# A change to a kernel

A Trainium2 kernel in Tile. Each change is traced through the code before it is run; then its result is given, and at the end why.

## The inputs

From the reference program:

~~~python
D_MODEL = 1024
BATCH = 1
SEQ = 1024
DEPTH = 1
N_MIXERS = 2
N_HYENA_LAYERS = (DEPTH + N_MIXERS - 1) // N_MIXERS
N_NA_LAYERS = DEPTH // N_MIXERS
GRID_W = 64
RMS_EPS = 1e-6
HY_SHORT_CONV = 3
HY_EMB_DIM = 33
HY_N_BANDS = (HY_EMB_DIM - 1) // 2
HY_FILTER_WIDTH = 64
HY_FAST_DECAY_PCT = 0.3
HY_SLOW_DECAY_PCT = 1.5
HY_DECAY_TARGET = 1e-2
NA_HEADS = 16
NA_HEAD_DIM = D_MODEL // NA_HEADS
NA_KH = 8
NA_KW = 16
FFN_HIDDEN = -(-8 * D_MODEL // (3 * 256)) * 256
CTX_LEN = 256
GLA_HEADS = 4
GLA_DK = 128
GLA_DV = 256
GLA_KW = GLA_HEADS * GLA_DK
GLA_VW = GLA_HEADS * GLA_DV
GATE_RANK = 16
GATE_NORM = 16.0
CHUNK = 64
ROPE_BASE = 10000.0
POOL_WINDOWS = (2, 4, 8, 16)
POOL_GROUPS = 4
POOL_W = D_MODEL
POOL_GW = POOL_W // POOL_GROUPS
EPS = 1e-6
IN_SPLITS = (GLA_KW, GLA_KW, GLA_VW, GLA_VW, GATE_RANK, GATE_RANK, POOL_W, POOL_W, D_MODEL, D_MODEL)
D_IN = 2 * GLA_KW + 2 * GLA_VW + 2 * GATE_RANK + 2 * POOL_W + 2 * D_MODEL
_drawn_inputs = setup_inputs
def setup_inputs(seed=0):
    out = dict(first_inputs(seed))
    for name, value in second_inputs(seed + 1).items():
        if name != "x":
            out[name + "_2"] = value
    return out
def setup_inputs(seed=0):
    import zlib
    import numpy as np
    out = dict(_drawn_inputs(seed))
    spreads = {}
    factors = {'norm_mix': 2.866,
     'norm_ffn': 10.955,
     'norm_final': 7.892,
     'hy_b_in': 3.208,
     'hy_conv_b': 3.071,
     'hy_f_b1': 8.0,
     'hy_f_b2': 8.0,
     'hy_f_b3': 8.0,
     'hy_f_freq': 8.0,
     'hy_decay': 3.054,
     'b_mod_2': 4.713,
     'hy_b_out': 8.0,
     'ctx_2': 3.375,
     'gla_norm_g_2': 5.334,
     'pool_scale_2': 5.01}
    for name, (base, spread) in spreads.items():
        noise = np.random.default_rng([zlib.crc32(name.encode()), seed]).standard_normal(out[name].shape)
        drawn = base * np.exp(spread * noise) if base else spread * noise
        out[name] = __import__('jax').numpy.asarray(drawn.astype(out[name].dtype))
    for name, factor in factors.items():
        out[name] = (out[name] * factor).astype(out[name].dtype)
    return out
~~~

## The kernel

This version passes the check below. Parts that the changes do not touch are left out, as marked.

~~~python
import math
from contextlib import ExitStack
import numpy as np
import concourse.bass as bass
import concourse.tile as tile
from concourse import mybir
from concourse._compat import with_exitstack
F32 = mybir.dt.float32
F32R = mybir.dt.float32r
AF = mybir.ActivationFunctionType
ALU = mybir.AluOpType
AX = mybir.AxisListType
PSUM = bass.MemoryType.PSUM
D = 1024
L = 1024
NT = 8
NF = 22
LCTX = 256
RMS_EPS = 1e-6
VECS = (
    ("norm_mix", 8), ("norm_ffn", 8), ("hy_b_in", 24), ("hy_conv_w", 72), ("hy_conv_b", 24),
    ("c_2", 8), ("c_ctx_2", 8), ("b_mod_2", 24), ("norm_g_2", 8), ("b_gate_f_2", 4),
    ("b_gate_b_2", 4), ("gla_norm_g_2", 2), ("pool_scale_2", 8),
)
VOFF = {}
_o = 0
for _n, _c in VECS:
    VOFF[_n] = (_o, _c)
    _o += _c
NVEC = _o
CFG = dict(nst=11, ydir=7, late=9, fh=2, order=("X1", "C0", "S1", "O0", "F0"), nff=(4, 4), nres=(4, 4), wr=2, hy=dict(z=4, x0=2, g=7, f=6), _=0)
LEVELS = (1, 2, 4, 8, 16, 32, 64)
SPEC = (1, 2, 3, 4, 5, 6, 7)
SIGMA = {1: -1.0, 2: -1.0, 4: -1.0, 5: -1.0, 3: 1.0, 6: 1.0, 7: 1.0}
def shape_constants():
    f64, f32 = np.float64, np.float32
    out = {}
    out["ident"] = np.eye(128, dtype=f32)
    b = np.arange(128, dtype=f64)
    j = np.arange(128, dtype=f64)
    fc = np.zeros((128, 25, 128), f64)
    ic = np.zeros((128, 25, 128), f64)
    for i, r in enumerate(SPEC):
        ang = 2.0 * np.pi * np.mod(np.outer(b, 16 * j + r), 2048) / 2048
        fc[:, 3 * i] = np.cos(ang)
        fc[:, 3 * i + 1] = np.sin(ang)
        fc[:, 3 * i + 2] = -np.sin(ang)
        sg = SIGMA[r] * 2.0 / 2048
        ic[:, 3 * i] = -sg * np.sin(ang).T
        ic[:, 3 * i + 1] = 2.0 / 2048 * np.cos(ang).T
        ic[:, 3 * i + 2] = sg * np.sin(ang).T
    h = np.arange(64, dtype=f64)
    a0 = 2.0 * np.pi * np.mod(np.outer(b, 16 * h), 2048) / 2048
# ... lines 54 to 66 left out
    out["ifftc"] = ic.reshape(128, 3200).astype(f32)
    t = np.linspace(0.0, 1.0, L, dtype=f32)[:, None]
    w = (2.0 * math.pi * np.arange(L, dtype=f32)[:, None] / L).astype(f32)
    bands = np.linspace(1e-4, 15, 16, dtype=f32)[None, :]
    feat = np.concatenate([t, np.cos(bands * w), -np.sin(bands * w)], axis=-1).astype(f32)
    back = np.concatenate([np.zeros((1, 33), f32), feat[:0:-1]], axis=0)
# ... lines 73 to 97 left out
        half = 1 << g
# ... lines 99 to 101 left out
    out["cnt"] = np.tile(1.0 / cnt.reshape(1, 64), (128, 1)).astype(f32)
    return out
class K:
    def __init__(s, ctx, tc, a):
        s.tc, s.nc, s.a, s.n, s.wp, s.pctx = tc, tc.nc, a, 0, None, None
        s.cp = ctx.enter_context(tc.tile_pool(name="cp", bufs=1))
        s.mp = ctx.enter_context(tc.tile_pool(name="mp", bufs=1))
        s.pp = ctx.enter_context(tc.tile_pool(name="pp", bufs=2, space=PSUM))
        nc = s.nc
        s.ident = s.const([128, 128], a["ident"])
        s.vec = s.const([128, NVEC], a["vecs"])
        s.ones = s.cp.tile([128, 128], F32, tag="ones", name="ones")
        nc.gpsimd.memset(s.ones, 1.0)
    def nm(s, p):
        s.n += 1
        return f"{p}{s.n}"
    def const(s, shape, src):
        n = s.nm("const")
        t = s.cp.tile(shape, F32, tag=n, name=n)
        s.nc.sync.dma_start(out=t, in_=src)
        return t
    def v(s, name, j=0, n=1):
        o = VOFF[name][0] + j
        return s.vec[:, o:o + n]
    def u(s, dt=F32, tag="y"):
        return s.wp.tile([128, 1024], dt, tag=tag, bufs=s.nu[tag], name=s.nm(tag))
    def half(s, n):
        return s.mp.tile([128, 512], F32R, tag=f"u{n}", bufs=16, name=s.nm("u"))
    def phase(s, **nu):
        if s.wp is not None:
            s.wctx.close()
        s.wctx = ExitStack()
        s.wp = s.wctx.enter_context(s.tc.tile_pool(name=s.nm("wp"), bufs=1))
        s.nu = nu
    def row(s, src, tag):
        t = s.u(tag=tag)
        s.nc.sync.dma_start(out=t, in_=src.broadcast_to((128, D)))
        return t
    def small(s, n=1, tag="sm", bufs=12):
        return s.mp.tile([128, n], F32, tag=tag, bufs=bufs, name=s.nm(tag))
    def ps(s, tag="pa"):
        pool = s.pp if tag == "pa" else s.pb
        return pool.tile([128, 1024], F32, tag=tag, bufs=2, name=s.nm(tag))
    def bank(s, tag):
        return s.pb.tile([128, 512], F32, tag=tag, bufs=2, name=s.nm(tag))
    def psum(s):
        if s.pctx is not None:
            s.pctx.close()
        s.pctx = ExitStack()
        s.pb = s.pctx.enter_context(s.tc.tile_pool(name=s.nm("pb"), bufs=2, space=PSUM))
    def wload(s, src):
        nc = s.nc
        raw = s.mp.tile([128, 1024], F32, tag="wr", bufs=CFG["wr"], name=s.nm("wr"))
        dst = raw if len(src.shape) == 2 else raw.rearrange("p (a b) -> p a b", a=src.shape[1])
        nc.sync.dma_start(out=dst, in_=src)
        h = s.mp.tile([128, 1024], F32R, tag="wh", bufs=2, name=s.nm("wh"))
        l = s.mp.tile([128, 1024], F32R, tag="wl", bufs=2, name=s.nm("wl"))
        nc.scalar.activation(h, raw, AF.Copy)
        nc.vector.tensor_tensor(l, raw, h, op=ALU.subtract)
        return h, l
    def wcols(s, w, c0):
        return s.wload(w[:, c0:c0 + 128].rearrange("(k p) c -> p k c", p=128))
    def split(s, x, tag=None):
        if tag is None:
            parts = []
            for n in range(2):
                h, l = s.half(n), s.half(n)
                xn = x[:, n * 512:n * 512 + 512]
                s.nc.scalar.activation(h, xn, AF.Copy)
                s.nc.vector.tensor_tensor(l, xn, h, op=ALU.subtract)
                parts.append((h, l))
            return [[p[i] for p in parts] for i in range(2)]
        h, l = s.u(F32R, tag), s.u(F32R, tag)
        s.nc.scalar.activation(h, x, AF.Copy)
        s.nc.vector.tensor_tensor(l, x, h, op=ALU.subtract)
        return [(x[:, 0:512], x[:, 512:1024]) for x in (h, l)]
    def mm_t(s, w, X, nk=8):
        nc = s.nc
        ps = s.ps()
        for n in range(2):
            m = slice(n * 512, n * 512 + 512)
            for k in range(nk):
                c = slice(k * 128, k * 128 + 128)
                for wi, xi in ((0, 0), (0, 1), (1, 0)):
                    nc.tensor.matmul(ps[:, m], lhsT=w[wi][:, c], rhs=X[k][xi][n],
                                     start=k == 0 and wi == 0 and xi == 0, stop=k == nk - 1 and wi == 1)
        return ps
    def mm_rows(s, X, W, t, tag="pb"):
        nc = s.nc
        ps = s.ps(tag)
        nk = len(W)
        c = slice(t % 4 * 128, t % 4 * 128 + 128)
        for k in range(nk):
            for xi, wi in ((0, 0), (0, 1), (1, 0)):
                for n in range(2):
                    m = slice(n * 512, n * 512 + 512)
                    nc.tensor.matmul(ps[:, m], lhsT=X[k][xi][t // 4][:, c], rhs=W[k][wi][n],
                                     start=k == 0 and xi == 0 and wi == 0, stop=k == nk - 1 and xi == 1)
        return ps
    def rsqrt(s, ss, n, scale):
        V = s.nc.vector
        tag = f"sm{n}"
        v, r, t = (s.small(n, tag, 6) for _ in range(3))
        i32 = mybir.dt.int32
        V.tensor_scalar(v, ss, scale, RMS_EPS, op0=ALU.mult, op1=ALU.add)
        V.tensor_scalar(t.bitcast(i32), v.bitcast(i32), 1, None, op0=ALU.logical_shift_right)
        V.tensor_scalar(r.bitcast(i32), t.bitcast(i32), -1.0, float(0x5F3759DF), op0=ALU.mult, op1=ALU.add)
        for _ in range(3):
            V.tensor_tensor(t, r, r, op=ALU.mult)
            V.scalar_tensor_tensor(t, t, -0.5, v, op0=ALU.mult, op1=ALU.mult)
            V.scalar_tensor_tensor(r, t, 1.5, r, op0=ALU.add, op1=ALU.mult)
        return r
    def rstd(s, xs, n, junk):
        ss = s.small(len(xs), f"ss{len(xs)}", 3)
        for i, x in enumerate(xs):
            s.nc.scalar.activation(junk[i], x, AF.Square, accum_out=ss[:, i:i + 1])
        return s.rsqrt(ss, len(xs), 1.0 / n)
    def halves(s):
        out = [([], []) for _ in range(8)]
        for n in range(2):
            for x in out:
                for y in x:
                    y.append(s.half(n))
        return out
    def transpose_split(s, xn, out, g, gain, shift=None):
        nc = s.nc
        G = len(xn)
        for k in range(0, 8, 2):
            ps = s.ps()
            for kk in range(2):
                for i in range(G):
                    nc.tensor.transpose(ps[:, kk * 512 + i * 128:kk * 512 + i * 128 + 128],
                                        xn[i][:, (k + kk) * 128:(k + kk) * 128 + 128], s.ident)
            for kk in range(2):
                h, l = (x[g // 4] for x in out[k + kk])
                cols = slice(g % 4 * 128, (g % 4 + G) * 128)
                src = ps[:, kk * 512:kk * 512 + G * 128]
                if shift is None:
                    nc.scalar.activation(h[:, cols], src, AF.Copy, scale=gain(k + kk))
                    nc.vector.scalar_tensor_tensor(l[:, cols], src, gain(k + kk), h[:, cols],
                                                   op0=ALU.mult, op1=ALU.subtract)
                else:
                    f = s.u(tag="w")
                    nc.scalar.activation(f[:, :G * 128], src, AF.Identity, scale=gain(k + kk), bias=shift(k + kk))
                    nc.scalar.activation(h[:, cols], f[:, :G * 128], AF.Copy)
                    nc.vector.tensor_tensor(l[:, cols], f[:, :G * 128], h[:, cols], op=ALU.subtract)
    def norm_t(s, get, gain, tag, groups=(4, 4), inplace=False):
        out = s.halves()
        g = 0
        for G in groups:
            xs = [get(t) for t in range(g, g + G)]
            junk = [s.u(tag=tag) for _ in range(G)]
            r = s.rstd(xs, D, junk)
            xn = xs if inplace else junk
            for i in range(G):
                s.nc.vector.tensor_scalar_mul(xn[i], xs[i], r[:, i:i + 1])
            s.transpose_split(xn, out, g, gain)
            g += G
        return out
    def filter_prelude(s):
        nc, a = s.nc, s.a
        fb = s.cp.tile([128, 3], F32, tag="fb", name="fb")
        fr = s.cp.tile([128, 1], F32, tag="fr", name="fr")
        for i in range(2):
            p = slice(64 * i, 64 * i + 64)
            nc.sync.dma_start(out=fb[p, :], in_=a["filt_b"])
            nc.sync.dma_start(out=fr[p, :], in_=a["hy_f_freq"].rearrange("o c -> c o"))
        frb = s.cp.tile([128, 3], F32, tag="frb", name="frb")
# ... lines 270 to 277 left out
        for i, wn in enumerate(("hy_f_w1", "hy_f_w2", "hy_f_w3")):
            rows = a[wn].shape[1]
            w = s.wp.tile([128, 128], F32, tag="fw", bufs=2, name=s.nm("fw"))
# ... lines 281 to 284 left out
            for n in range(2):
                ps = s.bank("pg")
                m = slice(n * 512, n * 512 + 512)
                nc.tensor.matmul(ps, lhsT=w, rhs=x[:, m], start=True, stop=True)
                nc.vector.tensor_scalar(arg[:, m], ps, fr, frb[:, i:i + 1], op0=ALU.mult, op1=ALU.add)
            nc.vector.tensor_scalar(k, arg, 1.0 / two_pi, magic, op0=ALU.mult, op1=ALU.add)
            nc.vector.tensor_scalar_add(k, k, -magic)
            for c in (c1, c2):
                nc.vector.scalar_tensor_tensor(arg, k, -c, arg, op0=ALU.mult, op1=ALU.add)
            nc.vector.tensor_scalar(arg, arg, pi, -pi, op0=ALU.min, op1=ALU.max)
            x = s.u(tag="f") if i < 2 else s.wp.tile([128, 1024], F32, tag="h3", bufs=1, name="h3")
            nc.scalar.activation(x, arg, AF.Sin)
        s.h3 = x
        s.wfb = []
        for i in range(2):
            t = s.wp.tile([128, 2, 128], F32, tag=f"wfb{i}", bufs=1, name=f"wfb{i}")
            nc.gpsimd.memset(t, 0.0)
            s.wfb.append(t)
        s.negt = s.wp.tile([128, 16], F32, tag="negt", bufs=1, name="negt")
        nc.sync.dma_start(out=s.negt, in_=a["negt"])
    def filter_taps(s, cg, tag="g"):
# ... lines 306 to 308 left out
        ab = s.wp.tile([128, 256], F32, tag="ab", bufs=1, name=s.nm("ab"))
        wf = s.wfb[cg % 2]
        dab = s.wp.tile([128, 2, 128], F32, tag="dab", bufs=2, name=s.nm("dab"))
# ... lines 312 to 333 left out
        ps = s.bank("pg")
# ... lines 335 to 340 left out
        sk = s.wp.tile([1, 128], F32, tag="sk", bufs=1, name=s.nm("sk"))
# ... lines 342 to 345 left out
    def radix_fwd(s, E_t, O_t, tag):
        nc = s.nc
        V = nc.vector
        k, c, t = math.sqrt(0.5), math.cos(math.pi / 8), math.tan(math.pi / 8)
        E, O = (x.rearrange("p (a c) -> p a c", a=8) for x in (E_t, O_t))
# ... lines 351 to 356 left out
        def tt(o, x, y, op):
            V.tensor_tensor(o, x, y, op=op)
        def stt(o, x, sc, y, op=ALU.add):
            V.scalar_tensor_tensor(o, x, sc, y, op0=ALU.mult, op1=op)
        A, S = ALU.add, ALU.subtract
# ... lines 362 to 393 left out
        ps = s.bank(tag).rearrange("p (r z c) -> p r z c", r=2, z=2)
# ... lines 395 to 409 left out
    def spectrum_g(s, g, tag="g"):
        nc = s.nc
        e = s.u(tag=tag)
        nc.vector.tensor_tensor(e, g[0], g[1], op=ALU.add)
        nc.vector.tensor_tensor(g[1], g[0], g[1], op=ALU.subtract)
        ys = s.radix_fwd(e, g[1], tag)
        out = [s.u(tag=tag) for _ in range(2)]
        for quarter in range(4):
            ps = s.dft_fwd(ys[quarter // 2], quarter, "pg")
            o = (quarter % 2) * 512
            nc.scalar.activation(out[quarter // 2][:, o:o + 512].rearrange("p (r z c) -> p r z c", r=2, z=2), ps, AF.Copy)
        return out
    def fft_conv(s, st, G):
        nc = s.nc
        V = nc.vector
        A, S = ALU.add, ALU.subtract
        ys = s.radix_fwd(st, st, "f")
        vt = [s.u(tag="f") for _ in range(2)]
        def half_tile():
            return s.wp.tile([128, 512], F32, tag="fh", bufs=CFG["fh"], name=s.nm("fh"))
        for quarter in range(4):
            X = s.dft_fwd(ys[quarter // 2], quarter, "pb")
# ... lines 432 to 456 left out
        def tt(o, x, y, op):
            V.tensor_tensor(o, x, y, op=op)
        def stt(o, x, sc, y, op=ALU.add):
            V.scalar_tensor_tensor(o, x, sc, y, op0=ALU.mult, op1=op)
# ... lines 461 to 463 left out
        P, M, R, T = w[:, 0:2], w[:, 2:4], w[:, 4:6], w[:, 6:8]
# ... lines 465 to 501 left out
    def short_conv(s, ps, m, tag):
        nc = s.nc
        t1 = s.u(tag=tag)
        w0, w1, w2 = (s.v("hy_conv_w", i * 24 + m) for i in range(3))
        nc.scalar.activation(t1, ps, AF.Identity, scale=w1, bias=s.cbias[:, m:m + 1])
        nc.vector.scalar_tensor_tensor(t1[:, 1:1024], ps[:, 0:1023], w0, t1[:, 1:1024], op0=ALU.mult, op1=ALU.add)
        nc.vector.scalar_tensor_tensor(t1[:, 0:1023], ps[:, 1:1024], w2, t1[:, 0:1023], op0=ALU.mult, op1=ALU.add)
        nc.vector.tensor_tensor(t1[:, 0:1024:1023], t1[:, 0:1024:1023], s.cfix[:, m], op=ALU.subtract)
        return t1
    def hyena(s):
# ... lines 512 to 515 left out
        def get(t):
            xt = s.u(tag="g" if t < 7 else "x0")
            nc.sync.dma_start(out=xt, in_=x[t * 128:t * 128 + 128, :])
            return xt
        HT = s.norm_t(get, lambda k: s.v("norm_mix", k), "z", inplace=True)
        s.cbias = s.wp.tile([128, 24], F32, bufs=1, tag="cbias", name="cbias")
        s.cfix = s.wp.tile([128, 24, 2], F32, bufs=1, tag="cfix", name="cfix")
        w = [s.v("hy_conv_w", i * 24, 24) for i in range(3)]
        b = s.v("hy_b_in", 0, 24)
        V = nc.vector
        V.tensor_tensor(s.cbias, w[0], w[1], op=ALU.add)
        V.tensor_tensor(s.cbias, s.cbias, w[2], op=ALU.add)
        V.tensor_tensor(s.cbias, s.cbias, b, op=ALU.mult)
# ... lines 529 to 533 left out
        def xv(cg):
            zz = {}
            for grp in (1, 2):
                m = grp * 8 + cg
                zz[grp] = s.short_conv(s.mm_t(s.wcols(w_in, m * 128), HT), m, "z")
            nc.gpsimd.tensor_tensor(zz[1], zz[1], zz[2], op=ALU.mult)
            ps = s.ps()
            for i in range(8):
                nc.tensor.transpose(ps[:, i * 128:i * 128 + 128], zz[1][:, i * 128:i * 128 + 128], s.ident)
            st = s.u(tag="z")
            nc.scalar.activation(st, ps, AF.Copy)
            return st
        def x0(cg):
            return s.short_conv(s.mm_t(s.wcols(w_in, cg * 128), HT), cg, "x0")
        def spec(cg):
            g, inv = s.filter_taps(cg)
            return s.spectrum_g(g), inv
        def conv(cg, st, G):
            return s.fft_conv(st, G)
        def fin(cg, y, inv, x0):
            yo = s.u(tag="f")
            nc.vector.scalar_tensor_tensor(yo, y, inv, x0, op0=ALU.mult, op1=ALU.mult)
            if cg < CFG["ydir"]:
                nc.gpsimd.dma_start(out=yT[cg * 128:cg * 128 + 128, :], in_=yo)
            else:
                Y[cg] = s.split(yo)
        s.filter_prelude()
        st = {0: xv(0)}
        fct = s.wp.tile([128, 3200], F32, tag="fc", bufs=1, name="fc")
# ... lines 563 to 565 left out
        s.ic = s.wp.tile([128, 3200], F32, tag="ic", bufs=1, name="ic")
        nc.sync.dma_start(out=s.ic, in_=a["ifftc"])
        ys, xs0, invs, Y = {}, {}, {}, {}
        seq = [(op[0], cg + int(op[1:])) for cg in range(8) for op in CFG["order"] if 0 <= cg + int(op[1:]) < 8]
        late = [e for e in seq if e[0] in "OF" and CFG["late"] <= e[1] < 7]
        seq = [e for e in seq if e not in late]
        i = seq.index(("C", 7)) + 1
        seq[i:i] = late
        if True:
            for what, c in seq:
                if what == "X" and c > 0:
                    st[c] = xv(c)
                elif what == "S" and c > 0:
                    sp[c] = spec(c)
                elif what == "C":
                    G, invs[c] = sp.pop(c)
                    ys[c] = conv(c, st.pop(c), G)
                elif what == "O":
                    xs0[c] = x0(c)
                elif what == "F":
                    fin(c, ys.pop(c), invs.pop(c), xs0.pop(c))
        for k in range(CFG["ydir"]):
            Y[k] = s.load_split(yT[k * 128:k * 128 + 128, :])
        return [Y[k] for k in range(8)]
    def load_split(s, src, tag=None, raw=None):
        nc = s.nc
        raw = s.u(tag=raw) if raw else s.mp.tile([128, 1024], F32, tag="wr", bufs=CFG["wr"], name=s.nm("wr"))
        nc.sync.dma_start(out=raw, in_=src)
        return s.split(raw, tag)
    def hyena_out(s, Y):
        nc, a = s.nc, s.a
        s.phase(x=8, y=9, w=4, c=8)
        s.psum()
        w = a["hy_w_out"][0]
        W = [s.load_split(w[k * 128:k * 128 + 128, :], "yyyycwwc"[k]) for k in range(8)]
        x = a["x"][0]
        bout = s.row(a["hy_b_out"][0:1, :], "c")
        X = []
        for t in range(8):
            xt = s.u(tag="x")
            nc.sync.dma_start(out=xt, in_=x[t * 128:t * 128 + 128, :])
            nc.gpsimd.tensor_tensor(xt, xt, bout, op=ALU.add)
            X.append(xt)
        for t in range(8):
            ps = s.mm_rows(Y, W, t, "pa" if t in (0, 1, 4, 5) else "pb")
            nc.vector.tensor_tensor(X[t], ps, X[t], op=ALU.add)
        return X
    def ffn(s, X, extra):
        nc, a = s.nc, s.a
        HT = s.norm_t(lambda t: X[t], lambda k: s.v("norm_ffn", k), "c", CFG["nff"])
        wg, wu, wd = a["ffn_w_gate"][0], a["ffn_w_up"][0], a["ffn_w_down"][0]
        def down(fs, A):
            W = [s.load_split(wd[f * 128:f * 128 + 128, :], "w") for f in fs]
            for t in range(8):
                ps = s.mm_rows(A, W, t)
                nc.vector.tensor_tensor(X[t], ps, X[t], op=ALU.add)
        prev = None
        for f0 in range(0, NF, 2):
            A = []
            for f in (f0, f0 + 1):
                pg = s.mm_t(s.wcols(wg, f * 128), HT)
                sg = s.u(tag="y")
                nc.scalar.activation(sg, pg, AF.Silu)
                pu = s.mm_t(s.wcols(wu, f * 128), HT)
                nc.vector.tensor_tensor(sg, pu, sg, op=ALU.mult)
                A.append(s.split(sg, "y"))
                if f == f0 and extra:
                    extra.pop(0)()
            if prev:
                down(*prev)
            if extra:
                extra.pop(0)()
            prev = (f0, f0 + 1), A
        down(*prev)
        return X
    def modulation(s, j, part):
        nc, a = s.nc, s.a
        V = nc.vector
        if j == 0 and part == 0:
            s.cs = s.cp.tile([128, 2, 8], F32, tag="cs", name="cs")
            for i, n in enumerate(("c_2", "c_ctx_2")):
                nc.scalar.activation(s.cs[:, i], s.v(n, 0, 8), AF.Silu)
            s.shift = s.cp.tile([128, 24, 2], F32, tag="mod", name="mod")
        if part == 0:
            s.macc = [s.u(tag="c") for _ in range(2)]
        mod, acc = s.shift, s.macc
        for k in range(4 * part, 4 * part + 4):
            raw = s.u(tag="c")
            nc.gpsimd.dma_start(out=raw, in_=a["w_mod_2"][0][k * 128:k * 128 + 128, j * D:j * D + D])
            for i in range(2):
                c = s.cs[:, i, k:k + 1]
                if k == 0:
                    V.tensor_scalar_mul(acc[i], raw, c)
                else:
                    V.scalar_tensor_tensor(acc[i], raw, c, acc[i], op0=ALU.mult, op1=ALU.add)
        if part == 0:
            return
        ps = s.ps()
        for i in range(2):
            for m in range(8):
                o = 16 * i + 2 * m
                nc.tensor.matmul(ps[:, o:o + 2], lhsT=acc[i][:, m * 128:m * 128 + 128], rhs=s.ones[:, 0:2], start=True, stop=True)
            V.tensor_tensor(mod[:, 8 * j:8 * j + 8, i], ps[:, 16 * i:16 * i + 16:2], s.v("b_mod_2", 8 * j, 8), op=ALU.add)
        if j == 1:
            s.gain = s.cp.tile([128, 8, 2], F32, tag="gain", name="gain")
            for i in range(2):
                V.scalar_tensor_tensor(s.gain[:, :, i], mod[:, 8:16, i], 1.0, s.v("norm_g_2", 0, 8),
                                       op0=ALU.add, op1=ALU.mult)
        if j == 2:
            s.gate_row = s.tc.dram_tile([1, D], F32, name="gate_row")
            nc.gpsimd.dma_start(out=s.gate_row[0].rearrange("(k p) -> p k", p=128), in_=mod[:, 16:24, 0])
    def gate_weights(s, tag):
        nc, a = s.nc, s.a
        t = s.u(tag=tag)
        nc.gpsimd.memset(t, 0.0)
        for i, d in enumerate("fb"):
            c = slice(512 * i, 512 * i + 512)
            nc.sync.dma_start(out=t[16 * i:16 * i + 16, c], in_=a[f"w_gate_up_{d}_2"][0])
            nc.sync.dma_start(out=t[32:33, c], in_=a[f"b_gate_{d}_2"][0:1])
        return t[:, 0:512], t[:, 512:1024]
    def lowrank(s, n):
        nc = s.nc
        raw = s.mp.tile([128, 1024], F32, tag="wr", bufs=CFG["wr"], name=s.nm("wr"))
        nc.gpsimd.memset(raw, 0.0)
        nc.sync.dma_start(out=raw.rearrange("p (k c) -> p k c", k=8)[:, :, 0:32],
                          in_=s.a["w_in_2"][0][:, 3072:3104].rearrange("(k p) c -> p k c", p=128))
        h = s.mp.tile([128, 1024], F32R, tag="wh", bufs=2, name=s.nm("wh"))
        l = s.mp.tile([128, 1024], F32R, tag="wl", bufs=2, name=s.nm("wl"))
        nc.scalar.activation(h, raw, AF.Copy)
        nc.vector.tensor_tensor(l, raw, h, op=ALU.subtract)
        return h, l
    def log_decay(s, ps, la, t):
        nc = s.nc
        nc.scalar.activation(t, ps, AF.Abs)
        nc.vector.tensor_scalar_min(la, ps, 0.0)
        nc.scalar.activation(t, t, AF.Exp, scale=-1.0)
        nc.scalar.activation(t, t, AF.Ln, bias=1.0)
        nc.vector.tensor_tensor(la, la, t, op=ALU.subtract)
    def context(s):
# ... lines 705 to 707 left out
        def x(k, i):
            return H[k // 4][i][k % 4 // 2][:, (k % 2) * 256:(k % 2) * 256 + 256]
# ... lines 710 to 744 left out
        def decays(i):
            ps = s.ps()
            la, tmp = s.u(tag="c"), s.u(tag="c")
            for t in range(2):
                nc.tensor.matmul(ps[:, t * 512:t * 512 + 512], lhsT=d["lr"][:, t * 128:t * 128 + 128], rhs=d["wup"][i], start=True, stop=True)
            s.log_decay(ps, la, tmp)
            pr = s.ps()
            for t in range(2):
                o = pr[:, t * 512:t * 512 + 512]
                far = t == (0 if i == 0 else 1)
                nc.tensor.matmul(o, lhsT=d["tri"][i], rhs=la[:, t * 512:t * 512 + 512], start=True, stop=not far)
                if far:
                    nc.tensor.matmul(o, lhsT=s.ones, rhs=la[:, (1 - t) * 512:(1 - t) * 512 + 512], start=False, stop=True)
            nc.scalar.activation(tmp, pr, AF.Exp, scale=1.0 / 16)
            decay.append(tmp)
        def project(g):
            ps = s.ps("pb")
            for q in range(4):
                W = s.wload(w[q * 256:q * 256 + 256, 512 + g * 512:1024 + g * 512].rearrange("(k p) c -> p k c", p=128))
                for t in range(2):
                    for kk in range(2):
                        k = 2 * q + kk
                        for xi, wi in ((0, 0), (1, 0), (0, 1)):
                            nc.tensor.matmul(ps[:, t * 512:t * 512 + 512], lhsT=x(k, xi)[:, t * 128:t * 128 + 128],
                                             rhs=W[wi][:, kk * 512:kk * 512 + 512],
                                             start=k == 0 and xi == 0 and wi == 0, stop=k == 7 and wi == 1)
            if g == 0:
                for i in range(2):
                    nc.vector.tensor_tensor(decay[i], ps, decay[i], op=ALU.mult)
            else:
                v = s.u(tag="c")
                nc.scalar.activation(v, ps, AF.Copy)
                kv.append(v)
        def states():
            s.ctx_states = s.tc.dram_tile([4, 2, 128, 256], F32, name="ctx_states")
            for i in range(2):
                ps = s.ps("pb")
                for h in range(4):
                    o = ps[:, h * 256:h * 256 + 256]
                    for t in range(2):
                        nc.tensor.matmul(o, lhsT=decay[i][:, t * 512 + h * 128:t * 512 + h * 128 + 128],
                                         rhs=kv[h // 2][:, t * 512 + (h % 2) * 256:t * 512 + (h % 2) * 256 + 256],
                                         start=t == 0, stop=t == 1)
                st = s.u(tag="c")
                nc.scalar.activation(st, ps, AF.Copy)
                nc.gpsimd.dma_start(out=s.ctx_states.rearrange("h i p c -> i p h c")[i],
                                    in_=st.rearrange("p (h c) -> p h c", h=4))
        return [inputs, gates, lambda: decays(0), lambda: decays(1), lambda: project(0), lambda: project(1),
                lambda: project(2), states]
    def residual_norm(s, X, steps):
        nc, a = s.nc, s.a
        V = nc.vector
        row = s.row(a["norm_final"].rearrange("(o d) -> o d", o=1), "w")
        s.x2 = s.tc.dram_tile([L, D], F32, name="x2")
        out = s.halves()
        g = 0
        for G in CFG["nres"]:
            ss = s.small(2 * G, f"rs{G}", 2)
            ys, junk = [], [s.u(tag="y") for _ in range(G)]
            for i in range(G):
                y = s.u(tag="y")
                x = X[g + i]
                nc.scalar.activation(junk[i], x, AF.Square, accum_out=ss[:, i:i + 1])
                V.tensor_tensor(y, x, row, op=ALU.mult)
                nc.scalar.activation(junk[i], y, AF.Square, accum_out=ss[:, G + i:G + i + 1])
                ys.append(y)
            r1 = s.rsqrt(ss[:, 0:G], G, 1.0 / D)
            q = s.small(G, f"q{G}", 4)
            V.tensor_tensor(q, r1, r1, op=ALU.mult)
            V.tensor_tensor(q, q, ss[:, G:2 * G], op=ALU.mult)
            r2 = s.rsqrt(q, G, 1.0 / D)
            V.tensor_tensor(r2, r2, r1, op=ALU.mult)
            for i in range(G):
                V.tensor_scalar_mul(junk[i], ys[i], r2[:, i:i + 1])
            s.transpose_split(junk, out, g, lambda k: s.gain[:, k, 0:1], lambda k: s.shift[:, k, 0:1])
            for i in range(G):
                V.tensor_scalar_mul(ys[i], ys[i], r1[:, i:i + 1])
                nc.gpsimd.dma_start(out=s.x2[(g + i) * 128:(g + i) * 128 + 128, :], in_=ys[i])
            g += G
            n = len(steps) if g == 8 else 1
            for _ in range(min(n, len(steps))):
                steps.pop(0)()
        return out
    def gla_setup(s, HT):
        nc, a = s.nc, s.a
        s.phase(la=2, rr=2, qk=2, v=2, lv=4, a=1, S=4, o=2, z=2, fl=2, wu=1)
        c = {}
        rope = s.wp.tile([128, 2048], F32, tag="rope", bufs=1, name="rope")
        nc.sync.dma_start(out=rope, in_=a["rope"])
        s.cos, s.sin = rope[:, 0:1024], rope[:, 1024:2048]
        s.swap = s.wp.tile([128, 128], F32, tag="swap", bufs=1, name="swap")
        nc.sync.dma_start(out=s.swap, in_=a["swap"])
        mf = s.u(tag="fl")
        nc.sync.dma_start(out=mf[:, 0:896], in_=a["masks"])
        s.mask = s.wp.tile([128, 7, 128], mybir.dt.uint32, tag="mask", bufs=1, name="mask")
        nc.vector.tensor_copy(s.mask.rearrange("p l i -> p (l i)"), mf[:, 0:896])
        s.wup = s.gate_weights("wu")
        ps = s.mm_t(s.lowrank(1024), HT)
        s.lr = s.wp.tile([128, 1024], F32, tag="lr", bufs=1, name="lr")
        nc.scalar.activation(s.lr, ps, AF.Copy)
        nc.gpsimd.memset(s.lr[32:33], 1.0)
        s.a_spill = s.tc.dram_tile([D, L], F32, name="a_spill")
    def gla_head(s, HT, h):
        nc, a = s.nc, s.a
        V, G = nc.vector, nc.gpsimd
        w = a["w_in_2"][0]
        A, S, MU = ALU.add, ALU.subtract, ALU.mult
        F = []
        for i in range(2):
            ps = s.ps()
            for n in range(2):
                nc.tensor.matmul(ps[:, n * 512:n * 512 + 512], lhsT=s.wup[i][:, h * 128:h * 128 + 128],
                                 rhs=s.lr[:, n * 512:n * 512 + 512], start=True, stop=True)
            la = s.u(tag="la")
            s.log_decay(ps, la, s.u(tag="lv"))
            F.append(la)
        qk = []
        for i in range(2):
            ps = s.mm_t(s.wcols(w, i * 512 + h * 128), HT)
            raw = s.u(tag="lv")
            nc.scalar.activation(raw, ps, AF.Copy, scale=128 ** -0.5 if i == 0 else 1.0)
            pr = s.ps("pb")
            for n in range(2):
                nc.tensor.matmul(pr[:, n * 512:n * 512 + 512], lhsT=s.swap, rhs=raw[:, n * 512:n * 512 + 512], start=True, stop=True)
            t = s.u(tag="qk")
            V.tensor_tensor(t, pr, s.sin, op=MU)
            G.tensor_tensor(raw, raw, s.cos, op=MU)
            V.tensor_tensor(t, t, raw, op=A)
            qk.append(t)
        q, k = qk
        W = [s.wload(w[j * 512:j * 512 + 512, 1024 + h * 256:1280 + h * 256].rearrange("(k p) c -> p k c", p=128))
             for j in range(2)]
        vs = []
        for g in range(2):
            ps = s.ps()
            for t in range(4):
                o = ps[:, t * 256:t * 256 + 256]
                for kk in range(8):
                    for xi, wi in ((0, 0), (0, 1), (1, 0)):
                        nc.tensor.matmul(o, lhsT=HT[kk][xi][g][:, t * 128:t * 128 + 128],
                                         rhs=W[kk // 4][wi][:, (kk % 4) * 256:(kk % 4) * 256 + 256],
                                         start=kk == 0 and xi == 0 and wi == 0, stop=kk == 7 and xi == 1)
            v = s.u(tag="v")
            nc.scalar.activation(v, ps, AF.Copy)
            vs.append(v)
        def vt(c, lo, n):
            o = (c % 4) * 256 + lo
            return vs[c // 4][:, o:o + n]
        At = s.u(tag="a")
        ps = s.ps("pb")
        for c in range(8):
            m = slice(c * 128, c * 128 + 128)
            nc.tensor.matmul(ps[:, m], lhsT=k[:, m], rhs=q[:, m], start=True, stop=True)
        nc.scalar.activation(At, ps, AF.Copy, scale=2.0)
        R = [s.u(tag="rr"), s.u(tag="rr")]
        for r in R:
            G.memset(r, 0.0)
        SC = 1.0 / 16
        for li, b in enumerate(LEVELS):
            nb = 512 // b
            def blk(x):
                return x.rearrange("p (n z b) -> p n z b", z=2, b=b)
            Ff, Fb, Rf, Rb = blk(F[0]), blk(F[1]), blk(R[0]), blk(R[1])
            Q = s.u(tag="lv")
# ... lines 909 to 911 left out
            if b > 1:
                Kt = s.u(tag="lv")
                nc.scalar.activation(blk(Kt)[:, :, 0], Rf[:, :, 0], AF.Exp, scale=SC)
                nc.scalar.activation(blk(Kt)[:, :, 1], Rb[:, :, 1], AF.Exp, scale=SC)
                V.tensor_tensor(Kt, Kt, k, op=MU)
            else:
                Kt = k
            ps = s.ps("pb")
            for c in range(8):
                m = slice(c * 128, c * 128 + 128)
                nc.tensor.matmul(ps[:, m], lhsT=Kt[:, m], rhs=Q[:, m], start=True, stop=True)
            V.copy_predicated(At.rearrange("p (c i) -> p c i", c=8),
                              s.mask[:, li:li + 1, :].broadcast_to((128, 8, 128)),
                              ps.rearrange("p (c i) -> p c i", c=8))
            def tot(x, z, j):
                return x[:, :, z, j:j + 1].broadcast_to((128, nb, b))
# ... lines 928 to 939 left out
            ps = s.ps("pb")
# ... lines 941 to 945 left out
            def sv(c):
                return st[c // 4][:, (c % 4) * 256:(c % 4) * 256 + 256]
# ... lines 948 to 950 left out
                ps = s.ps("pb")
# ... lines 952 to 970 left out
        O = []
        for e in range(2):
            ps = s.ps("pb")
# ... lines 974 to 982 left out
        ps = s.ps("pb")
# ... lines 984 to 996 left out
        rb = s.ps("pb")
# ... lines 998 to 1000 left out
        for e in range(2):
# ... lines 1002 to 1008 left out
            nc.gpsimd.dma_start(out=s.a_spill[r0:r0 + 128, :], in_=z)
    def fill(s, HT, ms, dst):
        nc = s.nc
        for m in ms:
            ps = s.mm_t(s.wcols(s.a["w_in_2"][0], 3104 + m * 128), HT)
            t = s.u(tag="fl")
            nc.scalar.activation(t, ps, AF.Copy)
            nc.scalar.dma_start(out=dst[m * 128:m * 128 + 128, :], in_=t)
    def mixer(s, HT):
        nc, a = s.nc, s.a
        V, G = nc.vector, nc.gpsimd
        A, S, MU = ALU.add, ALU.subtract, ALU.mult
        s.gla_setup(HT)
        late = s.tc.dram_tile([4 * D, L], F32, name="late")
# ... lines 1023 to 1026 left out
        def ld(src):
            t = s.u(tag="ld")
            nc.sync.dma_start(out=t, in_=src)
            return t
        def lt(j, m):
            r = j * D + m * 128
            return ld(late[r:r + 128, :])
        AT = [s.load_split(s.a_spill[k * 128:k * 128 + 128, :], "b", "ld") for k in range(8)]
        ma = s.tc.dram_tile([D, L], F32, name="ma")
        def branch_a(m):
            ps = s.mm_t(s.wcols(a["w_branch_a_2"][0], m * 128), AT)
            g = lt(2, m)
            nc.scalar.activation(g, g, AF.Sigmoid)
            V.tensor_tensor(g, ps, g, op=MU)
            nc.gpsimd.dma_start(out=ma[m * 128:m * 128 + 128, :], in_=g)
        cnt = s.wp.tile([128, 4, 2, 8], F32, tag="cnt", bufs=1, name="cnt")
        nc.sync.dma_start(out=cnt.rearrange("p g z t -> p (g z t)"), in_=a["cnt"])
        BT = []
        for g in range(4):
            half = 1 << g
            dT = []
            for e in range(2):
                r = (2 * g + e) * 128
                up = s.wp.tile([128, 1040], F32, tag="up", bufs=2, name=s.nm("up"))
# ... lines 1051 to 1054 left out
                for j in range(g + 1):
                    st = 1 << j
                    o = s.wp.tile([128, 1040], F32, tag="win", bufs=2, name=s.nm("win"))
# ... lines 1058 to 1063 left out
                for z, c0 in ((0, 0), (1, 1024 - half)):
                    tmp = s.small(8, "pe", 4)
                    V.tensor_tensor(tmp[:, 0:half], win[:, c0:c0 + half], cnt[:, g, z, 0:half], op=MU)
                    V.tensor_tensor(d[:, c0:c0 + half], tmp[:, 0:half], u[:, c0:c0 + half], op=S)
                dT.append(s.split(d, "t"))
                branch_a(2 * g + e)
            raw = s.u(tag="ld")
            nc.sync.dma_start(out=raw[:, 0:512].rearrange("p (k c) -> p k c", k=2),
                              in_=a["w_pool_2"][0, g].rearrange("(k p) c -> p k c", p=128))
            wh = s.mp.tile([128, 1024], F32R, tag="wh", bufs=2, name=s.nm("wh"))
            wl = s.mp.tile([128, 1024], F32R, tag="wl", bufs=2, name=s.nm("wl"))
            nc.scalar.activation(wh[:, 0:512], raw[:, 0:512], AF.Copy)
            V.tensor_tensor(wl[:, 0:512], raw[:, 0:512], wh[:, 0:512], op=S)
            for e in range(2):
                m = 2 * g + e
                ps = s.ps()
                for kk in range(2):
                    c = slice(kk * 256 + e * 128, kk * 256 + e * 128 + 128)
                    for wi, xi in ((0, 0), (0, 1), (1, 0)):
                        for n in range(2):
                            o = slice(n * 512, n * 512 + 512)
                            nc.tensor.matmul(ps[:, o], lhsT=(wh, wl)[wi][:, c], rhs=dT[kk][xi][n],
                                             start=kk == 0 and wi == 0 and xi == 0, stop=kk == 1 and wi == 1)
                z = lt(1, m)
                nc.scalar.activation(z, z, AF.Silu)
                V.scalar_tensor_tensor(z, ps, s.v("pool_scale_2", m), z, op0=MU, op1=MU)
                BT.append(s.split(z))
        M = []
        for m in range(8):
            ps = s.mm_t(s.wcols(a["w_branch_b_2"][0], m * 128), BT)
            g = lt(3, m)
            nc.scalar.activation(g, g, AF.Sigmoid)
            V.tensor_tensor(g, ps, g, op=MU)
            x = ld(ma[m * 128:m * 128 + 128, :])
            G.tensor_tensor(g, g, x, op=A)
            M.append(s.split(g, "b"))
        W = [s.load_split(a["w_out_2"][0][k * 128:k * 128 + 128, :], None, "ld") for k in range(8)]
        gate = s.u(tag="t")
# ... lines 1102 to 1108 left out
            V.tensor_tensor(y, ps, gate, op=MU)
            V.tensor_tensor(y, y, x, op=A)
            r = s.rstd([y], D, [x])
            V.scalar_tensor_tensor(y, y, r, fin, op0=MU, op1=MU)
            nc.sync.dma_start(out=a["out"][t * 128:t * 128 + 128, :], in_=y)
    def forward(s):
        yT = s.hyena()
        X = s.hyena_out(yT)
        steps = [lambda i=i: s.modulation(i // 2, i % 2) for i in range(6)] + s.context()
        s.ffn(X, steps[:CFG["nst"]])
        s.mixer(s.residual_norm(X, steps[CFG["nst"]:]))
@with_exitstack
def kernel_body(ctx: ExitStack, tc: tile.TileContext, a: dict):
    s = K(ctx, tc, a)
    s.forward()
    s.wctx.close()
    s.pctx.close()
_INS = [
    "x", "norm_final", "hy_w_in", "hy_f_w1", "hy_f_w2", "hy_f_w3", "hy_f_freq", "hy_f_wout", "hy_decay",
    "hy_skip", "hy_w_out", "hy_b_out", "ffn_w_gate", "ffn_w_up", "ffn_w_down", "ctx_2", "w_mod_2", "w_in_2",
    "w_gate_up_f_2", "b_gate_f_2", "w_gate_up_b_2", "b_gate_b_2", "w_pool_2", "w_branch_a_2", "w_branch_b_2",
    "w_out_2", "final_norm_g_2",
]
def kernel(**inputs):
# ... lines 1133 to 1142 left out
    for name, arr in host.items():
        arrays[f"in_{name}_dram"] = arr
        aps[name] = nc.dram_tensor(f"in_{name}_dram", arr.shape, mybir.dt.from_np(arr.dtype), kind="ExternalInput").ap()
    out = nc.dram_tensor("out_0_dram", (1, L, D), F32, kind="ExternalOutput").ap()
# ... lines 1147 to 1152 left out
~~~

## The check

Each version is built for the chip and then run in the instruction-level simulator with its race detector on. The run must end, and the outputs must be finite and agree with the reference within bounds. A version can fail by a data race, a semaphore race, a deadlock, NaN or inf, wrong values, a read of memory that it has not written, or a refusal by the build. The simulator fills memory that was never written with NaN and refuses most reads of bytes that still belong to an earlier tile. Tile gives a tile its slot at its first write; tiles of one tag take their slots in the order in which the code first writes them, while other ready work may be reordered; a deadlock over slots is found when the kernel is built. The race detector takes semaphore waits and drains, with what follows from them, as order. Queue order serves between TensorE's matmuls and transposes, except in the row-tile case below; on another engine it does not order a compute instruction's write after an earlier compute instruction's read, whatever the distance. It also counts as data races, when nothing orders them, two engines on one PSUM bank and 32-partition quadrant, reads included; two matmuls from different row tiles of one tiling mode into one bank and quadrant; and two Pool instructions in which different Q7 cores both read or both write the same 16 partitions, the cores being counted from each operand's start partition. A wait on an engine's compute instruction covers its earlier compute instructions. Most reads of SBUF or PSUM bytes last written under another tensor's name are refused, padding included.

## Change 1, to the kernel above

~~~diff
--- before.py
+++ after.py
@@ -28,7 +28,7 @@
     VOFF[_n] = (_o, _c)
     _o += _c
 NVEC = _o
-CFG = dict(nst=11, ydir=7, late=9, fh=2, order=("X1", "C0", "S1", "O0", "F0"), nff=(4, 4), nres=(4, 4), wr=2, hy=dict(z=4, x0=2, g=7, f=6), _=0)
+CFG = dict(nst=9, nst2=10, ydir=7, late=9, fh=2, order=("X1", "C0", "S1", "O0", "F0"), nff=(4, 4), nres=(4, 4), wr=2, hy=dict(z=4, x0=2, g=7, f=6), _=0)
 LEVELS = (1, 2, 4, 8, 16, 32, 64)
 SPEC = (1, 2, 3, 4, 5, 6, 7)
 SIGMA = {1: -1.0, 2: -1.0, 4: -1.0, 5: -1.0, 3: 1.0, 6: 1.0, 7: 1.0}
@@ -175,10 +175,10 @@
         s.nc.scalar.activation(h, x, AF.Copy)
         s.nc.vector.tensor_tensor(l, x, h, op=ALU.subtract)
         return [(x[:, 0:512], x[:, 512:1024]) for x in (h, l)]
-    def mm_t(s, w, X, nk=8):
-        nc = s.nc
-        ps = s.ps()
-        for n in range(2):
+    def mm_t(s, w, X, nk=8, halves=(0, 1), ps=None):
+        nc = s.nc
+        ps = ps or s.ps()
+        for n in halves:
             m = slice(n * 512, n * 512 + 512)
             for k in range(nk):
                 c = slice(k * 128, k * 128 + 128)
@@ -216,13 +216,10 @@
         for i, x in enumerate(xs):
             s.nc.scalar.activation(junk[i], x, AF.Square, accum_out=ss[:, i:i + 1])
         return s.rsqrt(ss, len(xs), 1.0 / n)
-    def halves(s):
-        out = [([], []) for _ in range(8)]
-        for n in range(2):
-            for x in out:
-                for y in x:
-                    y.append(s.half(n))
-        return out
+    def halves(s, out, n):
+        for x in out:
+            for y in x:
+                y.append(s.half(n))
     def transpose_split(s, xn, out, g, gain, shift=None):
         nc = s.nc
         G = len(xn)
@@ -246,7 +243,9 @@
                     nc.scalar.activation(h[:, cols], f[:, :G * 128], AF.Copy)
                     nc.vector.tensor_tensor(l[:, cols], f[:, :G * 128], h[:, cols], op=ALU.subtract)
     def norm_t(s, get, gain, tag, groups=(4, 4), inplace=False):
-        out = s.halves()
+        out = [([], []) for _ in range(8)]
+        for n in range(2):
+            s.halves(out, n)
         g = 0
         for G in groups:
             xs = [get(t) for t in range(g, g + G)]
@@ -610,17 +609,18 @@
             ps = s.mm_rows(Y, W, t, "pa" if t in (0, 1, 4, 5) else "pb")
             nc.vector.tensor_tensor(X[t], ps, X[t], op=ALU.add)
         return X
-    def ffn(s, X, extra):
+    def ffn(s, X, steps, after):
         nc, a = s.nc, s.a
         HT = s.norm_t(lambda t: X[t], lambda k: s.v("norm_ffn", k), "c", CFG["nff"])
         wg, wu, wd = a["ffn_w_gate"][0], a["ffn_w_up"][0], a["ffn_w_down"][0]
-        def down(fs, A):
-            W = [s.load_split(wd[f * 128:f * 128 + 128, :], "w") for f in fs]
-            for t in range(8):
+        def weights(fs):
+            return [s.load_split(wd[f * 128:f * 128 + 128, :], "w") for f in fs]
+        def down(A, W, ts=range(8)):
+            for t in ts:
                 ps = s.mm_rows(A, W, t)
                 nc.vector.tensor_tensor(X[t], ps, X[t], op=ALU.add)
         prev = None
-        for f0 in range(0, NF, 2):
+        for f0 in range(0, NF - 2, 2):
             A = []
             for f in (f0, f0 + 1):
                 pg = s.mm_t(s.wcols(wg, f * 128), HT)
@@ -629,15 +629,34 @@
                 pu = s.mm_t(s.wcols(wu, f * 128), HT)
                 nc.vector.tensor_tensor(sg, pu, sg, op=ALU.mult)
                 A.append(s.split(sg, "y"))
-                if f == f0 and extra:
-                    extra.pop(0)()
+                if f == f0 and steps:
+                    steps.pop(0)()
             if prev:
-                down(*prev)
-            if extra:
-                extra.pop(0)()
+                down(prev[1], weights(prev[0]))
+            if steps:
+                steps.pop(0)()
             prev = (f0, f0 + 1), A
-        down(*prev)
-        return X
+        down(prev[1], weights(prev[0]))
+        fs = NF - 2, NF - 1
+        A = [[[None, None], [None, None]] for _ in fs]
+        W = None
+        for n in range(2):
+            m = slice(n * 512, n * 512 + 512)
+            for i, f in enumerate(fs):
+                pg = s.mm_t(s.wcols(wg, f * 128), HT, halves=(n,))
+                y = s.u(tag="y")
+                sg = y[:, 0:512]
+                nc.scalar.activation(sg, pg[:, m], AF.Silu)
+                pu = s.mm_t(s.wcols(wu, f * 128), HT, halves=(n,))
+                nc.vector.tensor_tensor(sg, pu[:, m], sg, op=ALU.mult)
+                hl = s.u(F32R, "y")
+                h, l = hl[:, 0:512], hl[:, 512:1024]
+                nc.scalar.activation(h, sg, AF.Copy)
+                nc.vector.tensor_tensor(l, sg, h, op=ALU.subtract)
+                A[i][0][n], A[i][1][n] = h, l
+            W = W or weights(fs)
+            down(A, W, range(4 * n, 4 * n + 4))
+            after(n)
     def modulation(s, j, part):
         nc, a = s.nc, s.a
         V = nc.vector
@@ -791,23 +810,22 @@
                                     in_=st.rearrange("p (h c) -> p h c", h=4))
         return [inputs, gates, lambda: decays(0), lambda: decays(1), lambda: project(0), lambda: project(1),
                 lambda: project(2), states]
-    def residual_norm(s, X, steps):
+    def residual_norm(s, X):
         nc, a = s.nc, s.a
         V = nc.vector
-        row = s.row(a["norm_final"].rearrange("(o d) -> o d", o=1), "w")
         s.x2 = s.tc.dram_tile([L, D], F32, name="x2")
-        out = s.halves()
-        g = 0
-        for G in CFG["nres"]:
+        out = [([], []) for _ in range(8)]
+        G = 4
+        def step(n):
+            g = n * G
+            s.halves(out, n)
+            row = s.row(a["norm_final"].rearrange("(o d) -> o d", o=1), "w")
             ss = s.small(2 * G, f"rs{G}", 2)
-            ys, junk = [], [s.u(tag="y") for _ in range(G)]
-            for i in range(G):
-                y = s.u(tag="y")
-                x = X[g + i]
+            ys, junk = X[g:g + G], [s.u(tag="y") for _ in range(G)]
+            for i, x in enumerate(ys):
                 nc.scalar.activation(junk[i], x, AF.Square, accum_out=ss[:, i:i + 1])
-                V.tensor_tensor(y, x, row, op=ALU.mult)
-                nc.scalar.activation(junk[i], y, AF.Square, accum_out=ss[:, G + i:G + i + 1])
-                ys.append(y)
+                V.tensor_tensor(x, x, row, op=ALU.mult)
+                nc.scalar.activation(junk[i], x, AF.Square, accum_out=ss[:, G + i:G + i + 1])
             r1 = s.rsqrt(ss[:, 0:G], G, 1.0 / D)
             q = s.small(G, f"q{G}", 4)
             V.tensor_tensor(q, r1, r1, op=ALU.mult)
@@ -820,11 +838,7 @@
             for i in range(G):
                 V.tensor_scalar_mul(ys[i], ys[i], r1[:, i:i + 1])
                 nc.gpsimd.dma_start(out=s.x2[(g + i) * 128:(g + i) * 128 + 128, :], in_=ys[i])
-            g += G
-            n = len(steps) if g == 8 else 1
-            for _ in range(min(n, len(steps))):
-                steps.pop(0)()
-        return out
+        return out, step
     def gla_setup(s, HT):
         nc, a = s.nc, s.a
         s.phase(la=2, rr=2, qk=2, v=2, lv=4, a=1, S=4, o=2, z=2, fl=2, wu=1)
@@ -849,15 +863,6 @@
         V, G = nc.vector, nc.gpsimd
         w = a["w_in_2"][0]
         A, S, MU = ALU.add, ALU.subtract, ALU.mult
-        F = []
-        for i in range(2):
-            ps = s.ps()
-            for n in range(2):
-                nc.tensor.matmul(ps[:, n * 512:n * 512 + 512], lhsT=s.wup[i][:, h * 128:h * 128 + 128],
-                                 rhs=s.lr[:, n * 512:n * 512 + 512], start=True, stop=True)
-            la = s.u(tag="la")
-            s.log_decay(ps, la, s.u(tag="lv"))
-            F.append(la)
         qk = []
         for i in range(2):
             ps = s.mm_t(s.wcols(w, i * 512 + h * 128), HT)
@@ -872,6 +877,15 @@
             V.tensor_tensor(t, t, raw, op=A)
             qk.append(t)
         q, k = qk
+        F = []
+        for i in range(2):
+            ps = s.ps("pb")
+            for n in range(2):
+                nc.tensor.matmul(ps[:, n * 512:n * 512 + 512], lhsT=s.wup[i][:, h * 128:h * 128 + 128],
+                                 rhs=s.lr[:, n * 512:n * 512 + 512], start=True, stop=True)
+            la = s.u(tag="la")
+            s.log_decay(ps, la, s.u(tag="lv"))
+            F.append(la)
         W = [s.wload(w[j * 512:j * 512 + 512, 1024 + h * 256:1280 + h * 256].rearrange("(k p) c -> p k c", p=128))
              for j in range(2)]
         vs = []
@@ -1115,8 +1129,13 @@
         yT = s.hyena()
         X = s.hyena_out(yT)
         steps = [lambda i=i: s.modulation(i // 2, i % 2) for i in range(6)] + s.context()
-        s.ffn(X, steps[:CFG["nst"]])
-        s.mixer(s.residual_norm(X, steps[CFG["nst"]:]))
+        HT, norm = s.residual_norm(X)
+        def after(n):
+            norm(n)
+            for step in steps[CFG["nst"]:CFG["nst2"]] if n == 0 else steps[CFG["nst2"]:]:
+                step()
+        s.ffn(X, steps[:CFG["nst"]], after)
+        s.mixer(HT)
 @with_exitstack
 def kernel_body(ctx: ExitStack, tc: tile.TileContext, a: dict):
     s = K(ctx, tc, a)
~~~

### Trace

1. Diff by hunk.
 - CFG: `nst` 11 to 9, new `nst2=10`; these index the step list.
 - `mm_t`: takes `halves` and `ps`; touches PSUM tag `pa`.
 - `halves(out, n)`: makes 16 tiles of tag `u{n}` per call. `norm_t` calls it for both n.
 - `ffn`: the loop stops at NF-2; the last pair runs per half n, with `y` tiles, `W` of tag `w`, partial `down`, then `after(n)`.
 - `residual_norm`: returns `out, step`; the row (tag `w`) and junk (tag `y`) are made per step, and X is scaled in place.
 - `gla_head`: the F block moves after q/k, PSUM tag `pb`.
 - `forward`: steps split 9 / 1 / rest.

2. Step list. Six modulation steps plus eight context steps give 14. `steps[:9]` holds modulation 0..5, inputs, gates, decays(0). The loop `range(0, NF - 2, 2)` has ten trips with up to two pops each, so nine are spent by the fifth trip. `steps[9:10]` is decays(1) after n=0; `steps[10:]` is project(0..2) and states after n=1. The order is the same as before. `s.gain` and `s.shift` are written by modulation j=0..2, and the lambdas in `step` read them only later. Bodies of inputs and gates are left out; nothing is assumed of them.

3. `mm_t` with `halves=(n,)`. Only columns n*512.. of the `pa` tile are written, and the readers take `pg[:, m]` and `pu[:, m]` with the same m. `start` is true at k=0, wi=0, xi=0 of that half, which is one 2 KiB bank of its own. Does any reader touch the unwritten half? No: `AF.Silu` and the multiply both use m.

4. Half tiles. The ffn HT fills u0 with 16 and u1 with 16 tiles. In `step(0)`, `s.halves(out, 0)` needs 16 new u0 slots. The last readers of the old u0 are the n=0 `mm_t` calls for f=20 and 21, both before `after(0)`. u1 is read again at n=1 and renewed only in `step(1)`. In `transpose_split`, `x[g // 4]` is index 0 for g=0 and index 1 for g=4, each appended by then. This order holds.

5. `y` slots, 9 by `s.phase(x=8, y=9, w=4, c=8)`. At n=0 the pair takes sg, hl, sg, hl: 4. `junk` of step(0) takes 4, and n=1 takes 4 more. The n=0 four are released after `down(A, W, range(0, 4))`, since t//4 = 0 there. Junk 4 plus n=1's 4 is 8, within 9, so `y` by itself does not block.

6. `w` slots, 4. Per `load_split(..., "w")`, `split` makes `h, l = s.u(F32R, tag), s.u(F32R, tag)`: two tiles per f. `W = W or weights(fs)` at n=0 loads f=20 and f=21, so 4 tiles fill all 4 slots. The earlier pair's four are free by then, since `down(prev[1], weights(prev[0]))` is complete in code before.
 When is W released? `W or ...` keeps the list, and at n=1 `down(A, W, range(4, 8))` reads all four again. A release follows all accessors of a tile, so none of the four slots frees before the n=1 matmuls.

7. Between these two uses stands `after(0)`, which calls `norm(0)`, and there `row = s.row(a["norm_final"]..., "w")` asks for a fifth `w` tile. Its DMA is its first write and must wait for a W slot, that is, for the n=1 `down`.
 Could n=1 go ahead while the row waits? The scheduler may reorder other ready work, so this is not yet a deadlock. The n=1 chain has to be followed.

8. The n=1 `down` needs A[i][..][1], which needs pg and pu from `mm_t(..., halves=(1,))`, each a new tile of tag `pa` from `s.ps()`. Tiles of one tag are first written in code order. Before them in code, `step(0)` calls `transpose_split`, which makes four `pa` tiles (k = 0, 2, 4, 6), and decays(1) makes two more. So the n=1 pg cannot be first written before step(0)'s transposes have written theirs.

9. What do those transposes need? Their input is `junk[i]` after `V.tensor_scalar_mul(junk[i], ys[i], r2[...])`. r2 comes from q, which multiplies by `ss[:, G:2 * G]`; that sum is written by Square of x after `V.tensor_tensor(x, x, row, op=ALU.mult)`. So they need row.
 The cycle closes: row's `w` slot waits for the release of W; W waits for the n=1 `down`; that waits for pg of n=1; pg waits its turn in `pa` behind step(0)'s transposes; those wait for row. Every link is a slot or data dependency that no schedule breaks. Inside the same `transpose_split`, `f = s.u(tag="w")` is eight further `w` tiles under the same block.

10. Does any line raise the `w` count or switch the pool before this? The diff does not touch `s.phase(x=8, y=9, w=4, c=8)`, and the next printed `phase` call is in `gla_setup`, after `ffn`. In the unchanged kernel the row was made after the last `down`, so its slot came free; moving it between two uses of W removes that.

11. Remaining places. `ys = X[g:g + G]` with the in-place multiply: X[0..3] is complete after `down` for t 0..3, and n=1 writes only X[4..7]; the data order is sound. `gla_head`: F now uses `pb` after the swap products, and la is still made before the level loop reads `F[0]`. The `lv` tiles, 4 slots, have raw released after its add. Nothing there is met before the cycle of step 9, which stands at build time.

12. Weighing. The finding is certain on the printed lines: a fifth `w` tile is requested while four held ones are needed by later work that itself queues behind the requester through `pa`. No race or value question is reached. The forecast is that slot allocation finds a deadlock when the kernel is built.

Verdict before the run: it deadlocks (chance of passing: 3 in 100).

### Result

The version deadlocked.

~~~text
DeadlockException: Deadlock detected!
Tile w1201_9115 (needed by I-9116, InstDMACopy from kernel.py::138) is waiting for a slot of tag 'w' of pool 'wp638' (bufs=4); all of that tag's slots are held by w1176_9033, w1177_9034, w1179_9039, w1180_9040.
Tile wh1241_9333 (needed by I-9335, InstActivation from kernel.py::159) is waiting for a slot of tag 'wh' of pool 'mp' (bufs=2); all of that tag's slots are held by wh1231_9265, wh1236_9298.
Tile wr1296_9605 (needed by I-9606, InstDMACopy from kernel.py::156) is waiting for a slot of tag 'wr' of pool 'mp' (bufs=2); all of that tag's slots are held by wr1240_9331, wr1245_9364.
If the tiles on a line above must be live at the same time, raise bufs= for their tag or give some of them another tag.
  line 1167, in kernel: with tile.TileContext(nc) as tc:
~~~

## Trying a fix

Steps 6 to 10 found this: w1201_9115 is the norm row of `step(0)`, and the four holders of `w`, w1176, w1177, w1179 and w1180, are the retained W. Row and the eight `f` tiles need slots outside `w`; `y` has them without reloading W.

~~~diff
--- before.py
+++ after.py
@@ -221,5 +221,5 @@
             for y in x:
                 y.append(s.half(n))
-    def transpose_split(s, xn, out, g, gain, shift=None):
+    def transpose_split(s, xn, out, g, gain, shift=None, tag="w"):
         nc = s.nc
         G = len(xn)
@@ -239,5 +239,5 @@
                                                    op0=ALU.mult, op1=ALU.subtract)
                 else:
-                    f = s.u(tag="w")
+                    f = s.u(tag=tag)
                     nc.scalar.activation(f[:, :G * 128], src, AF.Identity, scale=gain(k + kk), bias=shift(k + kk))
                     nc.scalar.activation(h[:, cols], f[:, :G * 128], AF.Copy)
@@ -820,5 +820,5 @@
             g = n * G
             s.halves(out, n)
-            row = s.row(a["norm_final"].rearrange("(o d) -> o d", o=1), "w")
+            row = s.row(a["norm_final"].rearrange("(o d) -> o d", o=1), "y")
             ss = s.small(2 * G, f"rs{G}", 2)
             ys, junk = X[g:g + G], [s.u(tag="y") for _ in range(G)]
@@ -835,5 +835,5 @@
             for i in range(G):
                 V.tensor_scalar_mul(junk[i], ys[i], r2[:, i:i + 1])
-            s.transpose_split(junk, out, g, lambda k: s.gain[:, k, 0:1], lambda k: s.shift[:, k, 0:1])
+            s.transpose_split(junk, out, g, lambda k: s.gain[:, k, 0:1], lambda k: s.shift[:, k, 0:1], "y")
             for i in range(G):
                 V.tensor_scalar_mul(ys[i], ys[i], r1[:, i:i + 1])
~~~

At `after(0)` the pair's `y` tiles have had their last use. The row and four junk tiles take 5 of 9 slots, and each `f` is released after its split, so the transposes finish and the n=1 half can follow with W still held. No space is added. The remaining risk is a fault hidden behind the deadlock, in left-out context lines or the moved gate block; the printed slot counts make it small. Chance of passing: 88 in 100.

The patched version passed the check.

The run confirms that with the row and the `f` tiles in `y` the build completes and the check passes; the patched version was not run on a chip. The patch cures the fault, with W still loaded once. It gives up some slack: the row, junk and `f` tiles now share nine `y` slots with the n=1 pair. Reloading W at n=1 might also mend it, at the price of loading W twice. No run tested that, nor the row or the `f` move alone.

## Why change 1 failed

The deciding rules are stated with the check: a tile gets its slot at its first write, and tiles of one tag are first written in code order. A slot frees only after every accessor of its tile. Before the change the row and the residual `f` tiles were made after the last `down`, when no later work read W, so their slots came free.

On a chip. The build stops while the instructions are being ordered, so no program exists and nothing reaches a chip.

The trace in hindsight. The forecast was right. Steps 6 to 9 decided it, and they hold: four `w` tiles held across `after(0)`, a fifth requested, and the `pa` order closing the loop. The message confirms the first two links; it does not name the `pa` link. Recounted: two f times h and l is four; `range(0, NF - 2, 2)` gives ten trips; the step list is 14; `transpose_split` makes four `pa` tiles and eight `f` tiles; junk and the n=1 pair need eight of nine `y` slots in the failing version. The deadlock left the `gla_head` move untested; the patched version keeps it and passes. Step 2 left the bodies of inputs and gates open without resting on them.

To carry over. When a change inserts work between two uses of a held set of tiles, count the slots of every tag the inserted work requests. Then check whether the second use must wait for that work, through data it produces or through the first-write order of any tag.
